# A change to a kernel

A Trainium2 kernel in raw Bass. Each change is traced through the code before it is run; then its result is given, and at the end why.

## The inputs

From the reference program:

~~~python
D_MODEL = 1024
BATCH = 1
SEQ = 256
DEPTH = 2
NORM_EPS = 1e-6
D_FF = 2816
CONV_CH = 1024
CONV_WIDTH = 31
SSM_D_INNER = 1024
SSM_HEAD_DIM = 64
SSM_HEADS = SSM_D_INNER // SSM_HEAD_DIM
SSM_GROUPS = 2
SSM_STATE = 128
SSM_CONV_WIDTH = 4
SSM_CHUNK = 128
SSM_XBC = SSM_D_INNER + 2 * SSM_GROUPS * SSM_STATE
HYB_IN_COLS = 2 * CONV_CH + SSM_D_INNER + SSM_XBC + SSM_HEADS
HYB_MIX_WIDTH = CONV_CH + SSM_D_INNER
ATTN_HEAD_DIM = 64
ATTN_HEADS = 8
DILATED_PATTERNS = ((128, 1), (512, 4), (2048, 16))
ATTN_GROUPS = len(DILATED_PATTERNS)
ATTN_BLOCK = 128
ATTN_QKV_COLS = 3 * ATTN_GROUPS * ATTN_HEADS * ATTN_HEAD_DIM
ATTN_OUT_WIDTH = ATTN_HEADS * ATTN_HEAD_DIM
N_EVEN = (DEPTH + 1) // 2
N_ODD = DEPTH // 2
CHUNK = 64
RET_HEADS = 4
RET_DK = 128
RET_DV = 256
RET_QK = RET_HEADS * RET_DK
RET_V = RET_HEADS * RET_DV
ROPE_BASE = 10000.0
HG_HEADS = 8
HG_DK = 128
HG_DV = 128
HG_K = HG_HEADS * HG_DK
HG_V = HG_HEADS * HG_DV
HG_BLOCK = 16
SWA_HQ = 16
SWA_HKV = 4
def setup_inputs(seed=0):
    out = dict(first_inputs(seed))
    for name, value in second_inputs(seed + 1).items():
        if name != "x":
            out[name + "_2"] = value
    return out
def setup_inputs(seed=0):
    import zlib
    import numpy as np
    out = dict(_drawn_inputs(seed))
    spreads = {}
    factors = {'conv_ln_b': 3.483, 'hgrn_norm_g_2': 22.355, 'swa_sinks_2': 44.22}
    for name, (base, spread) in spreads.items():
        noise = np.random.default_rng([zlib.crc32(name.encode()), seed]).standard_normal(out[name].shape)
        drawn = base * np.exp(spread * noise) if base else spread * noise
        out[name] = jnp.asarray(drawn.astype(out[name].dtype))
    for name, factor in factors.items():
        out[name] = (out[name] * factor).astype(out[name].dtype)
    return out
~~~

## The kernel

This version passes the check below. Parts that the changes do not touch are left out, as marked.

~~~python
from contextlib import ExitStack
import numpy as np
# ... lines 3 to 8 stand in the diff
AX = mybir.AxisListType
P = 128
T = 256
NT = T // P
D = 1024
KC = D // P
COLS = 512
FF = 2816
FFB = FF // 256
# ... lines 18 to 21 left out
RING = 4
RING2 = 2
# ... lines 24 to 59 left out
    at, off = {}, 0
    for name, v in shape_constants().items():
        at[name] = (off, v.shape[1])
# ... lines 63 to 76 left out
class Events:
    def __init__(self, nc, ctx, known):
        self.nc, self.ctx, self.known = nc, ctx, known
        self.seen, self.count, self.sems = {}, {}, {}
    def sem(self, name):
        if name not in self.sems:
            self.sems[name] = self.ctx.enter_context(self.nc.semaphore(name))
            self.count.setdefault(name, 0)
        return self.sems[name]
    def value(self, name, key):
        assert not self.known or (name, key) in self.known, (name, key)
        return self.known.get((name, key), 1)
    def mark(self, name, key, inc=1):
        self.sem(name)
        self.count[name] += inc
        assert (name, key) not in self.seen, (name, key)
        self.seen[(name, key)] = self.count[name]
        return inc
    def start(self, name, stage):
        self.sem(name)
        self.seen[(name, ("start", stage))] = self.count[name]
    def base(self, name, stage):
        assert not self.known or (name, ("start", stage)) in self.known, (name, stage)
        return self.known.get((name, ("start", stage)), 1)
def build(nc, a, out, consts, known):
    ctx = ExitStack()
    with ctx:
        ev = Events(nc, ctx, known)
        cat, ccols = const_layout()
        def sb(name, shape, dt=F32):
            return ctx.enter_context(nc.sbuf_tensor(name, shape, dt))
        w1 = sb("w1", [P, RING, 4096])
        w2 = sb("w2", [P, RING2, 2, D])
        con = sb("con", [P, ccols])
        h = sb("h", [P, NT, D])
        u = sb("u", [P, KC, T])
        rows = sb("rows", [P, 2, D])
# ... lines 114 to 120 stand in the diff
        def cst(name):
            o, n = cat[name]
            return con[:, o:o + n]
        def view(off, *shape):
            n = int(np.prod(shape))
            assert off + n <= ARENA, (off, shape)
            v = arena[:, off:off + n]
            if len(shape) == 2:
# ... lines 129 to 134 left out
        def split(x, n):
            return x.rearrange("p (a b) -> p a b", a=n)
        def pcol(name, row):
            o = stack_at(name) + row
            return par[:, o:o + 1]
        used = [0]
# ... lines 141 to 144 left out
        ssq, msq, rot, rsd = cols(8), cols(8), cols(8), cols(8)
# ... lines 146 to 154 left out
        pe, act, dve, pool, sp = nc.tensor, nc.scalar, nc.vector, nc.gpsimd, nc.sync
        sem = ev.sem
        at = ev.value
        mark = ev.mark
# ... lines 159 to 169 left out
        last_fill = {}
        def bank(b):
            return acc[:, b, :] if b < 4 else (duo, aux)[(b - 4) // 2][:, b % 2, :]
        def bank_full(b):
            return sem(f"bank_full{b}")
        def filled_at(b, key):
            return at(f"bank_full{b}", key)
        def fill(b, key):
            last_fill[b] = key
            return mark(f"bank_full{b}", key)
        def claim(*banks):
            for b in banks:
                if b in last_fill and known:
                    name, count = known[("read", b, last_fill[b])]
                    pe.wait_ge(sem(name), count)
        def was_read(b, key, name):
            ev.seen[("read", b, key)] = (name, ev.count[name])
# ... lines 187 to 190 left out
        ring_pe, ring_sp = {"w1": 0, "w2": 0}, {"w1": 0, "w2": 0}
        def arrived():
            n = ring_pe["w1"]
            ring_pe["w1"] += 1
            pe.wait_ge(sem(f"w1_landed{n % RING}"), 32 * (n // RING + 1))
            return w1[:, n % RING, :]
        def released(ring, n, name, count=None):
            ev.seen[("release", ring, n)] = (name, ev.count[name] if count is None else count)
        def released_last(name):
            released("w1", ring_pe["w1"] - 1, name)
        def slot_free(ring):
            n = ring_sp[ring] - (RING if ring == "w1" else RING2)
            if n >= 0 and known:
                name, count = known[("release", ring, n)]
                sp.wait_ge(sem(name), count)
        def load(*blocks):
            for parts in blocks:
# ... lines 208 to 210 left out
                for dst, src in parts(w1[:, n % RING, :]):
                    sp.dma_start(dst, src).then_inc(sem(f"w1_landed{n % RING}"), 16)
        def col_block(w, c0):
            def parts(slot):
                s = slot.rearrange("p (t n) -> p t n", n=COLS)
                src = w.rearrange("(t p) n -> p t n", p=P)
                return [(s[:, 4 * i:4 * i + 4, :], src[:, 4 * i:4 * i + 4, c0:c0 + COLS]) for i in range(2)]
            return parts
        def row_block(w, r0):
            def parts(slot):
                s = slot.rearrange("p (t n) -> p t n", n=D)
                src = w[r0:r0 + 4 * P, :].rearrange("(t p) n -> p t n", p=P)
                return [(s[:, 2 * i:2 * i + 2, :], src[:, 2 * i:2 * i + 2, :]) for i in range(2)]
            return parts
        def pe_cols_tm(src, key):
            slot = arrived().rearrange("p (t n) -> p t n", n=COLS)
            for t in range(NT):
# ... lines 228 to 231 left out
                m.then_inc(bank_full(4 + t), fill(4 + t, key))
            released_last("bank_full5")
        def pe_cols_fm(src, key):
            slot = arrived().rearrange("p (t n) -> p t n", n=COLS)
            for b in range(2):
# ... lines 237 to 242 left out
                m.then_inc(bank_full(4 + b), fill(4 + b, key))
            released_last("bank_full5")
        def pe_rows_acc(src, chunks, key):
            claim(0, 1, 2, 3)
            for blk in range(chunks // 4):
                slot = arrived().rearrange("p (t n) -> p t n", n=D)
                for t in range(NT):
                    for half in range(2):
# ... lines 251 to 255 left out
                        if kk == chunks - 1:
                            m.then_inc(bank_full(2 * t + half), fill(2 * t + half, key))
# ... lines 258 to 262 left out
        def pe_to_fm(src, chunks, key):
            for c in range(chunks):
                b = 6 + (c // 2) % 2
                if c % 2 == 0:
                    claim(b)
                for t in range(NT):
                    m = pe.transpose(bank(b)[:, (c % 2) * T + t * P:(c % 2) * T + (t + 1) * P],
                                     src[:, t, c * P:(c + 1) * P], cst("ident"))
                if c % 2:
                    m.then_inc(bank_full(b), fill(b, (key, c // 2)))
        def act_to_fm(dst, chunks, key, gain=None):
            for c in range(0, chunks, 2):
                b = 6 + (c // 2) % 2
                act.wait_ge(bank_full(b), filled_at(b, (key, c // 2)))
                if gain is None:
                    m = act.activation(dst[:, c:c + 2, :], split(bank(b), 2), ACT.Copy)
                else:
                    act.activation(dst[:, c, :], bank(b)[:, 0:T], ACT.Copy, scale=gain(c))
                    m = act.activation(dst[:, c + 1, :], bank(b)[:, T:2 * T], ACT.Copy, scale=gain(c + 1))
                m.then_inc(sem("fm_ready"), mark("fm_ready", (key, c // 2)))
                was_read(b, (key, c // 2), "fm_ready")
        def pe_fm_wait(key, chunks):
            pe.wait_ge(sem("fm_ready"), at("fm_ready", (key, chunks // 2 - 1)))
        def dve_mean(key, n, scale, eps):
            dve.wait_ge(sem("sumsq"), at("sumsq", key))
            dve.tensor_scalar(msq[:, 0:n], ssq[:, 0:n], scale, eps, ALU.mult, ALU.add)\
                .then_inc(sem("meansq"), mark("meansq", key))
        def act_root(key, n):
            act.wait_ge(sem("meansq"), at("meansq", key))
            act.activation(rot[:, 0:n], msq[:, 0:n], ACT.Sqrt).then_inc(sem("root"), mark("root", key))
        def dve_recip(key, n):
            dve.wait_ge(sem("root"), at("root", key))
            V(dve.reciprocal(rsd[:, 0:n], rot[:, 0:n]))
        hn = view(0, NT, D)
        junk = view(2048, NT, D)
        def pe_prenorm(key):
            pe.wait_ge(sem("normed"), at("normed", (key, 1)))
            pe_to_fm(hn, KC, key)
            pe_fm_wait(key, KC)
        def act_prenorm(key, row):
            act.wait_ge(sem("h_ready"), at("h_ready", key))
            for t in range(NT):
                m = act.activation(junk[:, t, :], h[:, t, :], ACT.Square, accum_out=ssq[:, t:t + 1])
            m.then_inc(sem("sumsq"), mark("sumsq", key))
            act_root(key, 2)
            act_to_fm(u, KC, key, gain=lambda c: pcol("norm_g", row * 8 + c))
        def dve_prenorm(key):
            dve_mean(key, 2, 1.0 / D, 1e-6)
            dve_recip(key, 2)
            for t in range(NT):
                dve.tensor_scalar(hn[:, t, :], h[:, t, :], rsd[:, t:t + 1], None, ALU.mult)\
                    .then_inc(sem("normed"), mark("normed", (key, t)))
# ... lines 315 to 320 left out
            m.then_inc(sem("sumsq"), mark("sumsq", key))
            act_root(key, 2)
        def dve_postnorm(key, factor, next_key):
            dve.wait_ge(sem("sumsq"), at("sumsq", key))
# ... lines 325 to 330 left out
            for t in range(NT):
                for half in range(2):
                    cut = slice(half * 512, (half + 1) * 512)
# ... lines 334 to 342 left out
            m.then_inc(sem("h_ready"), mark("h_ready", next_key))
        def dve_layernorm(key, with_acc, next_key):
            if with_acc == "experts":
                V(dve.scalar_tensor_tensor(out=h[:, :, :], in0=h[:, :, :], scalar=ALPHA, in1=ysum[:, :, :],
                                           op0=ALU.mult, op1=ALU.add))
                with dve.If(overflows(dve)):
                    dve_ffn("over", NE * MOEB, NE, True)
                    for t in range(NT):
                        for half in range(2):
                            dve.wait_ge(bank_full(2 * t + half), filled_at(2 * t + half, "over"))
                            cut = slice(half * 512, (half + 1) * 512)
# ... lines 354 to 356 left out
            elif with_acc:
                for t in range(NT):
                    for half in range(2):
                        dve.wait_ge(bank_full(2 * t + half), filled_at(2 * t + half, key))
                        cut = slice(half * 512, (half + 1) * 512)
# ... lines 362 to 366 left out
            else:
                dve.wait_ge(sem("h_ready"), at("h_ready", key))
# ... lines 369 to 382 left out
            m.then_inc(sem("h_ready"), mark("h_ready", next_key))
        def pool_rows(key, previous, gain, bias=None):
            if previous is not None:
                pool.wait_ge(sem("h_ready"), at("h_ready", previous))
            pool.dma_start(rows[:, 0, :], gain.partition_broadcast(P))\
                .then_inc(sem("rows_landed"), mark("rows_landed", key if bias is None else (key, 0), 16))
# ... lines 389 to 391 left out
        silu = view(4096, NT, 256)
        hid = view(4608, NT, 256)
        hidT = view(5120, 2, T)
        def loop_blocks(engine, total, body, step):
            trips = (total - 2) // body
            step(0, -1)
            step(0, 0)
            with engine.Fori(0, trips) as i:
                for j in range(1, body + 1):
                    step(i, j)
            for n in range(2 + trips * body, total):
                step(trips, n - 1 - trips * body)
        def pe_ffn(key, total, body):
            r1, r2 = ring_pe["w1"], ring_pe["w2"]
            hid0, hidT0 = ev.base("hidden_ready", key), ev.base("hidT_ready", key)
# ... lines 407 to 410 left out
            def up(i, j):
                n1 = r1 + 1 + j
                pe.wait_ge(sem(f"w1_landed{n1 % RING}"), 32 * (n1 // RING + 1) + 32 * (body // RING) * i)
                slot = w1[:, n1 % RING, :].rearrange("p (t n) -> p t n", n=COLS)
                for t in range(NT):
                    if j < 0:
                        claim(4 + t)
                    else:
                        pe.wait_ge(sem("hidden_ready"), hid0 + 2 * j + t + 1 + 2 * body * i)
                    for k in range(KC):
                        m = pe.matmul(bank(4 + t), u[:, k, t * P:(t + 1) * P], slot[:, k, :],
                                      start=(k == 0), stop=(k == KC - 1))
                    m.then_inc(bank_full(4 + t), 1)
            def turn(i, j):
                if j < 0:
                    claim(6)
                pe.wait_ge(sem("hidden_ready"), hid0 + 2 * (j + 2) + 2 * body * i)
                for c in range(2):
                    for t in range(NT):
                        m = pe.transpose(bank(6)[:, c * T + t * P:c * T + (t + 1) * P],
                                         hid[:, t, c * P:(c + 1) * P], cst("ident"))
                m.then_inc(bank_full(6), 1)
            def down(i, j, first=False, last=False):
                if first:
                    claim(0, 1, 2, 3)
                n2 = r2 + 1 + j
                pe.wait_ge(sem(f"w2_landed{n2 % RING2}"), 16 * (n2 // RING2 + 1) + 16 * (body // RING2) * i)
                pe.wait_ge(sem("hidT_ready"), hidT0 + j + 2 + body * i)
                for t in range(NT):
                    for half in range(2):
                        for c in range(2):
                            m = pe.matmul(acc[:, 2 * t + half, :], hidT[:, c, t * P:(t + 1) * P],
                                          w2[:, n2 % RING2, c, half * 512:(half + 1) * 512],
                                          start=(first and c == 0), stop=(last and c == 1),
                                          skip_group_check=True)
                        if last:
                            m.then_inc(bank_full(2 * t + half), fill(2 * t + half, key))
                if not last:
                    m.then_inc(sem("w2_used"), 1)
            def step(i, j):
                up(i, j)
                if j >= 0:
                    down(i, j - 1, first=(j == 0))
                turn(i, j)
            loop_blocks(pe, total, body, step)
            trips = (total - 2) // body
# ... lines 457 to 467 left out
        def act_ffn(key, total, body):
            full0 = [ev.base(f"bank_full{b}", key) for b in (4, 5, 6)]
            ev.start("silu_ready", key)
            ev.start("hidT_ready", key)
            def step(i, j):
                for t in range(NT):
                    act.wait_ge(bank_full(4 + t), full0[t] + 2 + j + body * i)
                    act.activation(silu[:, t, :], bank(4 + t)[:, 0:256], ACT.Silu)\
                       .then_inc(sem("silu_ready"), 1)
                act.wait_ge(bank_full(6), full0[2] + 2 + j + body * i)
                act.activation(hidT[:, :, :], split(bank(6), 2), ACT.Copy).then_inc(sem("hidT_ready"), 1)
# ... lines 479 to 482 left out
        def dve_ffn(key, total, body, moe):
            silu0 = ev.base("silu_ready", key)
            ev.start("hidden_ready", key)
            def step(i, j):
                for t in range(NT):
                    dve.wait_ge(sem("silu_ready"), silu0 + 2 * (1 + j) + t + 1 + 2 * body * i)
                    if moe:
                        e = (1 + j) % NE
                        m = dve.scalar_tensor_tensor(out=hid[:, t, :], in0=silu[:, t, :],
                                                     scalar=gates[:, t * NE + e:t * NE + e + 1],
                                                     in1=bank(4 + t)[:, 256:512], op0=ALU.mult, op1=ALU.mult)
                    else:
                        m = dve.tensor_tensor(hid[:, t, :], silu[:, t, :], bank(4 + t)[:, 256:512], ALU.mult)
                    m.then_inc(sem("hidden_ready"), 1)
            loop_blocks(dve, total, body, step)
            ev.count["hidden_ready"] += 2 * total
            for t in range(NT):
                was_read(4 + t, ("ffn", key), "hidden_ready")
        def sp_ffn(key, total, body, gate, up, down):
            r1, r2 = ring_sp["w1"], ring_sp["w2"]
            full5, used2 = ev.base("bank_full5", key), ev.base("w2_used", key)
            def step(i, n):
                n1, n2 = r1 + n, r2 + n
                if n < RING:
                    slot_free("w1")
                else:
                    sp.wait_ge(bank_full(5), full5 + n - RING + 1 + body * i)
                slot = w1[:, n1 % RING, :].rearrange("p (t n) -> p t n", n=COLS)
                for half, src in enumerate((gate(n, i), up(n, i))):
                    sp.dma_start(slot[:, :, half * 256:(half + 1) * 256], src)\
                      .then_inc(sem(f"w1_landed{n1 % RING}"), 16)
                if n < RING2:
# ... lines 515 to 520 stand in the diff
                ring_sp["w1"] += 1
                ring_sp["w2"] += 1
            trips = (total - RING) // body
            with sp.Fori(0, trips) as i:
                for n in range(RING, RING + body):
                    step(i, n)
            for n in range(RING + trips * body, total):
                step(trips, n - trips * body)
            ring_sp["w1"] = r1 + total
            ring_sp["w2"] = r2 + total
        def dense_sources(wg, wu, wd, body):
            g, uu = (x.rearrange("(t p) n -> p t n", p=P) for x in (wg, wu))
            d = wd.rearrange("(b c p) n -> b p c n", c=2, p=P)
            return (lambda n, i: g[:, :, bass.ds(256 * n + 256 * body * i, 256)],
                    lambda n, i: uu[:, :, bass.ds(256 * n + 256 * body * i, 256)],
                    lambda n, i: d[bass.ds(n + body * i, 1)].rearrange("b p c n -> p (b c) n"))
        def moe_sources(wg, wu, wd):
            def cols_of(w):
# ... lines 539 to 552 left out
        def pe_moe():
            r1, r2 = ring_pe["w1"], ring_pe["w2"]
# ... lines 555 to 569 left out
            def down(i, b):
                n2 = r2 + b
                pe.wait_ge(sem(f"w2_landed{n2 % RING2}"), 16 * (n2 // RING2 + 1) + 16 * (BODY // RING2) * i)
                pe.wait_ge(sem("moe_hidT"), BODY * i + b + 1)
                if b == MOEB:
                    pe.wait_ge(sem("moe_ye"), 4 * i + 2)
                for half in range(2):
                    for c in range(2):
                        m = pe.matmul(bank(half), mhidT[:, c, :], w2[:, n2 % RING2, c, half * 512:(half + 1) * 512],
                                      start=(b % MOEB == 0 and c == 0), stop=(b % MOEB == MOEB - 1 and c == 1),
                                      skip_group_check=True)
                m.then_inc(sem("moe_down"), 1)
# ... lines 582 to 590 left out
            with pe.Fori(0, NE // 2) as i:
                for b in range(BODY):
                    e, c = b // MOEB, b % MOEB
                    n1 = r1 + b
                    pe.wait_ge(sem(f"w1_landed{n1 % RING}"), 32 * (n1 // RING + 1) + 32 * (BODY // RING) * i)
# ... lines 596 to 598 left out
                    slot = w1[:, n1 % RING, :].rearrange("p (t n) -> p t n", n=COLS)
# ... lines 600 to 621 left out
        def act_moe():
            def moved(i, e):
# ... lines 624 to 628 left out
                act.activation(mWT[e % 2][:, :], bank(7)[:, 0:T], ACT.Copy).then_inc(sem("moe_moved"), 1)
# ... lines 630 to 635 left out
            with act.Fori(0, NE // 2) as i:
                for b in range(BODY):
                    act.wait_ge(sem("moe_up"), BODY * i + b + 1)
                    act.activation(msilu[:, :], bank(4)[:, 0:256], ACT.Silu).then_inc(sem("moe_silu"), 1)
# ... lines 640 to 642 left out
                    act.activation(mhidT[:, :, :], split(bank(6)[:, 0:256], 2), ACT.Copy).then_inc(sem("moe_hidT"), 1)
# ... lines 644 to 649 left out
        def dve_moe():
# ... lines 651 to 660 left out
            def add(i, e):
                for t in range(NT):
                    for half in range(2):
                        dve.wait_ge(sem("moe_scattered"), 8 * i + 4 * e + 2 * t + half + 1)
                        cut = slice(half * 512, (half + 1) * 512)
# ... lines 666 to 686 left out
        def sp_moe(wg, wu, wd):
            r1, r2 = ring_sp["w1"], ring_sp["w2"]
            g, uu = (x.rearrange("e (t p) n -> e p t n", p=P) for x in (wg, wu))
            d = wd.rearrange("e (b c p) n -> e b p c n", c=2, p=P)
            def step(i, n):
                e, c = n // MOEB, n % MOEB
                n1, n2 = r1 + n, r2 + n
                if n < RING:
                    slot_free("w1")
                else:
                    sp.wait_ge(sem("moe_up"), BODY * i + n - RING + 1)
                slot = w1[:, n1 % RING, :].rearrange("p (t n) -> p t n", n=COLS)
                for half, w in enumerate((g, uu)):
                    src = w[bass.ds(2 * i + e, 1)].rearrange("e p t n -> p (e t) n")[:, :, c * 256:(c + 1) * 256]
                    sp.dma_start(slot[:, :, half * 256:(half + 1) * 256], src)\
                      .then_inc(sem(f"w1_landed{n1 % RING}"), 16)
# ... lines 703 to 841 left out
            pe.wait_ge(sem("normed"), at("normed", ("A", "y", 1)))
# ... lines 843 to 906 left out
            m.then_inc(sem("sumsq"), mark("sumsq", ("A", "y")))
# ... lines 908 to 910 left out
            dve.wait_ge(sem("fm_ready"), at("fm_ready", (("mixA", "pre"), 3)))
# ... lines 912 to 1008 left out
                    .then_inc(sem("normed"), mark("normed", ("A", "y", t)))
# ... lines 1010 to 1207 left out
            m.then_inc(sem("sumsq"), mark("sumsq", (l, "ro")))
# ... lines 1209 to 1584 left out
        def pe_router():
# ... lines 1586 to 1590 left out
            m.then_inc(bank_full(4), fill(4, "router"))
# ... lines 1592 to 1598 left out
            pe.matmul(bank(5)[:, 2 * NE:3 * NE], cst("ones"), c1, start=False, stop=True)\
              .then_inc(bank_full(5), fill(5, "places"))
# ... lines 1601 to 1645 left out
        def act_start():
# ... lines 1647 to 1652 left out
            for name, n in STACK:
                v = a[name]
                v = v.rearrange({2: "a (c p) -> (a c) p", 3: "a b (c p) -> (a b c) p"}[len(v.shape)], p=P)
                row = 0
# ... lines 1657 to 1661 left out
            for dst, src in loads:
                act.dma_start(dst, src).then_inc(sem("start_loads"), 16)
# ... lines 1664 to 1674 left out
        def pe_start():
# ... lines 1676 to 1679 left out
            m.then_inc(bank_full(6), fill(6, "stack"))
        def dve_start():
            dve.wait_ge(sem("par"), at("par", 0))
            lb = stack_at("hgrn_lower_bounds_2")
            dve.tensor_tensor(lbd, par[:, lb + 8:lb + 16], par[:, lb:lb + 8], ALU.subtract)\
# ... lines 1685 to 1689 left out
            V(dve.tensor_tensor(lbA[:, 0:8], lb2[:, 0:8], lb1[:, 0:8], ALU.subtract))
            V(dve.tensor_tensor(lbC[:, 0:8], lb3[:, 0:8], lb1[:, 0:8], ALU.subtract))
            dve.wait_ge(sem("start_loads"), at("start_loads", 0))
            dve.tensor_copy(tmp1, lbA[:, 0:1]).then_inc(sem("h_ready"), mark("h_ready", ("ffn00", "pre")))
        FIRST = [("ffn00", 0, 0, 0.5), ("mixA", 0, 2, 1.0), ("ffn01", 0, 4, 0.5),
                 ("ffn10", 1, 0, 0.5), ("mixB", 1, 2, 1.0), ("ffn11", 1, 4, 0.5)]
        block = ctx.enter_context(nc.Block())
        def pe_h_to_fm(key):
            pe.wait_ge(sem("h_ready"), at("h_ready", key))
            pe_to_fm(h, KC, key)
            pe_fm_wait(key, KC)
        @block.tensor
# ... lines 1702 to 1723 stand in the diff
                        pe_ffn("over", NE * MOEB, NE)
        @block.scalar
# ... lines 1726 to 1738 stand in the diff
                act_to_fm(u, KC, ("h", l))
                act_retention(l)
# ... lines 1741 to 1750 stand in the diff
                        act_ffn("over", NE * MOEB, NE)
                act_root(("ff", l), 2)
        @block.vector
# ... lines 1754 to 1766 stand in the diff
                dve_retention(l)
                dve_hgrn(l)
# ... lines 1769 to 1775 stand in the diff
                    dve_moe()
                    dve_layernorm(("ff", 1), "experts", ("h", 2))
        @block.gpsimd
        def _(_e):
            prev = None
            for n, (key, layer, g, _) in enumerate(FIRST):
                pool_rows(key, prev, a["norm_g"][layer, g + 1])
                prev = (FIRST[n + 1][0], "pre") if n + 1 < len(FIRST) else "ln_in"
            pool_rows("ln_in", prev, a["ln_in_g_2"], a["ln_in_b_2"])
            prev = ("h", 0)
            for l in range(2):
                pool_rows(("mix", l), prev, a["ln_mix_g_2"][l], a["ln_mix_b_2"][l])
                pool_rows(("ff", l), ("f", l), a["ln_ffn_g_2"][l], a["ln_ffn_b_2"][l])
                prev = ("h", l + 1)
        @block.sync
        def _(_e):
            for key, layer, g, _ in FIRST:
                if key == "mixA":
                    w = a["hyb_w_in"][0]
                    sp.wait_ge(sem("h_ready"), at("h_ready", ("mixA", "pre")))
                    sp.dma_start(wdt[:, :, :], w[:, 4608:4624].rearrange("(t p) n -> p t n", p=P))\
                      .then_inc(sem("wdt_landed"), 16)
                    load(*[col_block(w, c) for _, _, c in KEYS_A])
                    load(*[col_block(w, 3072 + 512 * i) for i in range(3)])
                    load(*[col_block(w, 2048 + 512 * i) for i in range(2)])
                    load(*[row_block(a["hyb_w_out"][0], 512 * i) for i in range(4)])
                elif key == "mixB":
                    load(*[col_block(a["attn_w_qkv"][0], 512 * i) for i in range(9)])
# ... lines 1804 to 1810 stand in the diff
                    load(*[col_block(w, c) for c in starts])
                wcols(0, 512, 1024, 1536, 2048, 2560, 8704, 9216)
                load(*[row_block(a["ret_w_out_2"][l], 512 * i) for i in range(2)])
                wcols(3072, 3584, 4096, 4608, 5120, 5632, 6144, 6656, 9728, 10240)
                load(*[row_block(a["hgrn_w_out_2"][l], 512 * i) for i in range(2)])
                wcols(7168, 7680, 8192, 10752, 11264)
# ... lines 1817 to 1824 stand in the diff
                    with sp.If(overflows(sp)):
                        sp_ffn("over", NE * MOEB, NE, *moe_sources(*experts))
            sp.wait_ge(sem("h_ready"), at("h_ready", ("h", 2)))
            sp.dma_start(out[0].rearrange("(t p) d -> p t d", p=P), h[:, :, :]).then_inc(sem("stored"), 16)
            sp.wait_ge(sem("stored"), 16)
    return ev.seen
INS = ["x", "norm_g", "ffn_w1", "ffn_w2", "hyb_w_in", "conv_dw_w", "conv_dw_b", "conv_ln_g", "conv_ln_b",
       "ssm_conv_w", "ssm_conv_b", "ssm_dt_bias", "ssm_a_log", "ssm_d", "ssm_norm_g", "hyb_w_out", "attn_w_qkv",
       "attn_w_o", "ln_in_g_2", "ln_in_b_2", "w_in_2", "ret_w_out_2", "hgrn_lower_bounds_2", "hgrn_norm_g_2",
       "hgrn_w_out_2", "swa_sinks_2", "swa_w_out_2", "w_o_2", "ln_mix_g_2", "ln_mix_b_2", "ffn_w_gate_2",
       "ffn_w_up_2", "ffn_w_down_2", "moe_router_2", "moe_w_gate_2", "moe_w_up_2", "moe_w_down_2", "ln_ffn_g_2",
       "ln_ffn_b_2"]
def program(nc, shapes, known):
# ... lines 1838 to 1840 left out
    out = nc.dram_tensor("out_0_dram", (1, T, D), F32, kind="ExternalOutput").ap()
# ... lines 1842 to 1853 left out
~~~

## The check

Each version is built for the chip and then run in the instruction-level simulator with its race detector on. The run must end, and the outputs must be finite and agree with the reference within bounds. A version can fail by a data race, a semaphore race, a deadlock, NaN or inf, wrong values, a read of memory that it has not written, or a refusal by the build. The simulator fills memory that was never written with NaN and refuses most reads of bytes that still belong to an earlier tile. The race detector takes semaphore waits and drains, with what follows from them, as order. Queue order serves between TensorE's matmuls and transposes, except in the row-tile case below; on another engine it does not order a compute instruction's write after an earlier compute instruction's read, whatever the distance. It also counts as data races, when nothing orders them, two engines on one PSUM bank and 32-partition quadrant, reads included; two matmuls from different row tiles of one tiling mode into one bank and quadrant; and two Pool instructions in which different Q7 cores both read or both write the same 16 partitions, the cores being counted from each operand's start partition. A wait on an engine's compute instruction covers its earlier compute instructions. Most reads of SBUF or PSUM bytes last written under another tensor's name are refused, padding included.

## Change 1, to the kernel above

~~~diff
--- before.py
+++ after.py
@@ -3,6 +3,7 @@
 import concourse.bass as bass
 from concourse import mybir
 F32 = mybir.dt.float32
+F32R = mybir.dt.float32r
 U32 = mybir.dt.uint32
 ACT = mybir.ActivationFunctionType
 ALU = mybir.AluOpType
@@ -114,7 +115,15 @@
         par = sb("par", [P, STACKS * P])
         small = sb("small", [P, 512])
         ARENA = 21760
-        arena = sb("arena", [P, ARENA])
+        with nc.sbuf_tensor("arena", [P, ARENA], F32) as arena:
+            pass
+        sb("under_normed", [P, 2048])
+        ul = sb("u_low", [P, KC, T], F32R)
+        sb("under_hidden", [P, 1024])
+        hT = sb("hidden_T_split", [P, 2, 2, T], F32R)
+        uh = sb("u_high", [P, KC, T], F32R)
+        units = sb("weights_split", [P, 3, 2, 2048], F32R)
+        sb("arena_rest", [P, ARENA - 20480])
         acc = ctx.enter_context(nc.psum_tensor("acc", [P, 4, 512], F32))
         duo = ctx.enter_context(nc.psum_tensor("duo", [P, 2, 512], F32))
         aux = ctx.enter_context(nc.psum_tensor("aux", [P, 2, 512], F32))
@@ -515,6 +524,237 @@
                     slot_free("w2")
                 else:
                     sp.wait_ge(sem("w2_used"), used2 + n - RING2 + 1 + body * i)
+                sp.dma_start(w2[:, n2 % RING2, :, :], down(n, i)).then_inc(sem(f"w2_landed{n2 % RING2}"), 16)
+            for n in range(RING):
+                step(0, n)
+                ring_sp["w1"] += 1
+                ring_sp["w2"] += 1
+            trips = (total - RING) // body
+            with sp.Fori(0, trips) as i:
+                for n in range(RING, RING + body):
+                    step(i, n)
+            for n in range(RING + trips * body, total):
+                step(trips, n - trips * body)
+            ring_sp["w1"] = r1 + total
+            ring_sp["w2"] = r2 + total
+        ffn_rings = {}
+        def act_to_fm_split(key, gain=None):
+            for c in range(0, KC, 2):
+                b = 6 + (c // 2) % 2
+                act.wait_ge(bank_full(b), filled_at(b, (key, c // 2)))
+                if gain is None:
+                    m = act.activation(uh[:, c:c + 2, :], split(bank(b), 2), ACT.Copy)
+                else:
+                    act.activation(uh[:, c, :], bank(b)[:, 0:T], ACT.Copy, scale=gain(c))
+                    m = act.activation(uh[:, c + 1, :], bank(b)[:, T:2 * T], ACT.Copy, scale=gain(c + 1))
+                m.then_inc(sem("fm_high"), mark("fm_high", (key, c // 2)))
+        def dve_to_fm_split(key, gain=None):
+            for c in range(0, KC, 2):
+                b = 6 + (c // 2) % 2
+                dve.wait_ge(sem("fm_high"), at("fm_high", (key, c // 2)))
+                if gain is None:
+                    m = dve.tensor_tensor(ul[:, c:c + 2, :], split(bank(b), 2), uh[:, c:c + 2, :], ALU.subtract)
+                else:
+                    for x in range(2):
+                        m = dve.scalar_tensor_tensor(out=ul[:, c + x, :], in0=bank(b)[:, x * T:(x + 1) * T],
+                                                     scalar=gain(c + x), in1=uh[:, c + x, :],
+                                                     op0=ALU.mult, op1=ALU.subtract)
+                m.then_inc(sem("fm_ready"), mark("fm_ready", (key, c // 2)))
+                was_read(b, (key, c // 2), "fm_ready")
+        def products(bank_out, x_hi, x_lo, w_hi, w_lo, first, last):
+            pe.matmul(bank_out, x_hi, w_hi, start=first, stop=False, skip_group_check=True)
+            pe.matmul(bank_out, x_hi, w_lo, start=False, stop=False, skip_group_check=True)
+            return pe.matmul(bank_out, x_lo, w_hi, start=False, stop=last, skip_group_check=True)
+        def pe_dense(key, fm_key, total, body):
+            ffn_rings[key] = ring_pe["w1"], ring_pe["w2"]
+            split0 = [ev.base(f"unit_split{x}", key) for x in range(3)]
+            hid0, hidT0 = ev.base("hidden_ready", key), ev.base("hidT_ready", key)
+            for name in ("bank_full4", "bank_full5", "bank_full6", "unit_used0", "unit_used2"):
+                ev.start(name, key)
+            def up(i, j):
+                for x in range(2):
+                    pe.wait_ge(sem(f"unit_split{x}"), split0[x] + j + 2 + body * i)
+                    if j < 0:
+                        pe.wait_ge(sem("fm_ready"), at("fm_ready", (fm_key, 2 * x + 1)))
+                    whi, wlo = (units[:, x, y, :].rearrange("p (t n) -> p t n", n=COLS) for y in range(2))
+                    for t in range(NT):
+                        if x == 0 and j < 0:
+                            claim(4 + t)
+                        elif x == 0:
+                            pe.wait_ge(sem("hidden_ready"), hid0 + 2 * j + t + 1 + 2 * body * i)
+                        cut = slice(t * P, (t + 1) * P)
+                        for k in range(4):
+                            m = products(bank(4 + t), uh[:, 4 * x + k, cut], ul[:, 4 * x + k, cut],
+                                         whi[:, k, :], wlo[:, k, :], first=(x == 0 and k == 0),
+                                         last=(x == 1 and k == 3))
+                        if x == 1:
+                            m.then_inc(bank_full(4 + t), 1)
+                    if x == 0:
+                        m.then_inc(sem("unit_used0"), 1)
+            def turn(i, j):
+                if j < 0:
+                    claim(6)
+                pe.wait_ge(sem("hidden_ready"), hid0 + 2 * (j + 2) + 2 * body * i)
+                for c in range(2):
+                    for t in range(NT):
+                        m = pe.transpose(bank(6)[:, c * T + t * P:c * T + (t + 1) * P],
+                                         hid[:, t, c * P:(c + 1) * P], cst("ident"))
+                m.then_inc(bank_full(6), 1)
+            def down(i, j, first=False, last=False):
+                if first:
+                    claim(0, 1, 2, 3)
+                pe.wait_ge(sem("unit_split2"), split0[2] + j + 2 + body * i)
+                pe.wait_ge(sem("hidT_ready"), hidT0 + j + 2 + body * i)
+                whi, wlo = (units[:, 2, y, :].rearrange("p (t n) -> p t n", n=D) for y in range(2))
+                for t in range(NT):
+                    for half in range(2):
+                        cut, cols_of = slice(t * P, (t + 1) * P), slice(half * 512, (half + 1) * 512)
+                        for c in range(2):
+                            m = products(acc[:, 2 * t + half, :], hT[:, 0, c, cut], hT[:, 1, c, cut],
+                                         whi[:, c, cols_of], wlo[:, c, cols_of],
+                                         first=(first and c == 0), last=(last and c == 1))
+                        if last:
+                            m.then_inc(bank_full(2 * t + half), fill(2 * t + half, key))
+                if not last:
+                    m.then_inc(sem("unit_used2"), 1)
+            def step(i, j):
+                up(i, j)
+                if j >= 0:
+                    down(i, j - 1, first=(j == 0))
+                turn(i, j)
+            loop_blocks(pe, total, body, step)
+            trips = (total - 2) // body
+            down(trips, total - 2 - trips * body, last=True)
+            ring_pe["w1"] += total
+            ring_pe["w2"] += total
+            for b in (4, 5, 6):
+                ev.count[f"bank_full{b}"] += total
+                last_fill[b] = ("ffn", key)
+            ev.count["unit_used0"] += total
+            ev.count["unit_used2"] += total - 1
+        def act_unit(key, x, i, n, body):
+            r1, r2 = ffn_rings[key]
+            used = ("unit_used0", "bank_full5", "unit_used2")[x]
+            if x == 2:
+                n2 = r2 + n
+                act.wait_ge(sem(f"w2_landed{n2 % RING2}"), 16 * (n2 // RING2 + 1) + 16 * (body // RING2) * i)
+                src = w2[:, n2 % RING2, :, :].rearrange("p c n -> p (c n)")
+            else:
+                n1 = r1 + n
+                act.wait_ge(sem(f"w1_landed{n1 % RING}"), 32 * (n1 // RING + 1) + 32 * (body // RING) * i)
+                src = w1[:, n1 % RING, 2048 * x:2048 * (x + 1)]
+            if n > 0:
+                act.wait_ge(sem(used), ev.base(used, key) + n + body * i)
+            for piece in range(2):
+                cut = slice(1024 * piece, 1024 * (piece + 1))
+                act.activation(units[:, x, 0, cut], src[:, cut], ACT.Copy).then_inc(sem(f"unit_hi{x}"), 1)
+        def dve_unit(key, x, i, n, body, pieces=(0, 1)):
+            r1, r2 = ffn_rings[key]
+            if x == 2:
+                src = w2[:, (r2 + n) % RING2, :, :].rearrange("p c n -> p (c n)")
+            else:
+                src = w1[:, (r1 + n) % RING, 2048 * x:2048 * (x + 1)]
+            for piece in pieces:
+                cut = slice(1024 * piece, 1024 * (piece + 1))
+                dve.wait_ge(sem(f"unit_hi{x}"), ev.base(f"unit_hi{x}", key) + 2 * n + piece + 1 + 2 * body * i)
+                m = dve.tensor_tensor(units[:, x, 1, cut], src[:, cut], units[:, x, 0, cut], ALU.subtract)
+            if 1 in pieces:
+                m.then_inc(sem(f"unit_split{x}"), 1)
+        def is_last(i, j, total, body):
+            return isinstance(i, int) and 1 + j + body * i == total - 1
+        def act_dense(key, total, body):
+            full0 = [ev.base(f"bank_full{b}", key) for b in (4, 5, 6)]
+            ev.start("silu_ready", key)
+            ev.start("hidT_high", key)
+            def step(i, j):
+                more = not is_last(i, j, total, body)
+                if more:
+                    act_unit(key, 0, i, j + 2, body)
+                for t in range(NT):
+                    act.wait_ge(bank_full(4 + t), full0[t] + 2 + j + body * i)
+                    act.activation(silu[:, t, :], bank(4 + t)[:, 0:256], ACT.Silu)\
+                       .then_inc(sem("silu_ready"), 1)
+                if more:
+                    act_unit(key, 1, i, j + 2, body)
+                act.wait_ge(bank_full(6), full0[2] + 2 + j + body * i)
+                act.activation(hT[:, 0, :, :], split(bank(6), 2), ACT.Copy).then_inc(sem("hidT_high"), 1)
+                act_unit(key, 2, i, j + 1, body)
+            loop_blocks(act, total, body, step)
+            ev.count["silu_ready"] += 2 * total
+            ev.count["hidT_high"] += total
+            for x in range(3):
+                ev.count[f"unit_hi{x}"] += 2 * total
+        def dve_dense(key, total, body):
+            silu0, high0 = ev.base("silu_ready", key), ev.base("hidT_high", key)
+            ev.start("hidden_ready", key)
+            ev.start("hidT_ready", key)
+            def step(i, j):
+                more = not is_last(i, j, total, body)
+                if more:
+                    dve_unit(key, 0, i, j + 2, body)
+                for t in range(NT):
+                    dve.wait_ge(sem("silu_ready"), silu0 + 2 * (1 + j) + t + 1 + 2 * body * i)
+                    dve.tensor_tensor(hid[:, t, :], silu[:, t, :], bank(4 + t)[:, 256:512], ALU.mult)\
+                       .then_inc(sem("hidden_ready"), 1)
+                if more:
+                    dve_unit(key, 1, i, j + 2, body)
+                dve.wait_ge(sem("hidT_high"), high0 + 2 + j + body * i)
+                dve.tensor_tensor(hT[:, 1, :, :], split(bank(6), 2), hT[:, 0, :, :], ALU.subtract)\
+                   .then_inc(sem("hidT_ready"), 1)
+                dve_unit(key, 2, i, j + 1, body)
+            loop_blocks(dve, total, body, step)
+            ev.count["hidden_ready"] += 2 * total
+            ev.count["hidT_ready"] += total
+            r1, r2 = ffn_rings[key]
+            for n in range(total):
+                released("w1", r1 + n, "unit_split1", ev.count["unit_split1"] + n + 1)
+                released("w2", r2 + n, "unit_split2", ev.count["unit_split2"] + n + 1)
+            for x in range(3):
+                ev.count[f"unit_split{x}"] += total
+            for t in range(NT):
+                was_read(4 + t, ("ffn", key), "hidden_ready")
+            was_read(6, ("ffn", key), "hidT_ready")
+        def act_first_unit(key):
+            for x in range(3):
+                ev.start(f"unit_hi{x}", key)
+            act_unit(key, 0, 0, 0, 4)
+        def act_dense_prenorm(key, row):
+            act.wait_ge(sem("h_ready"), at("h_ready", (key, "pre")))
+            for t in range(NT):
+                m = act.activation(junk[:, t, :], h[:, t, :], ACT.Square, accum_out=ssq[:, t:t + 1])
+            m.then_inc(sem("sumsq"), mark("sumsq", (key, "pre")))
+            act_first_unit(key)
+            act_root((key, "pre"), 2)
+            act_to_fm_split((key, "pre"), gain=lambda c: pcol("norm_g", row * 8 + c))
+            act_unit(key, 1, 0, 0, 4)
+        def dve_dense_prenorm(key, row):
+            for x in range(3):
+                ev.start(f"unit_split{x}", key)
+            dve_mean((key, "pre"), 2, 1.0 / D, 1e-6)
+            dve_recip((key, "pre"), 2)
+            for t in range(NT):
+                dve.tensor_scalar(hn[:, t, :], h[:, t, :], rsd[:, t:t + 1], None, ALU.mult)\
+                    .then_inc(sem("normed"), mark("normed", ((key, "pre"), t)))
+            dve_unit(key, 0, 0, 0, 4)
+            dve_to_fm_split((key, "pre"), gain=lambda c: pcol("norm_g", row * 8 + c))
+            dve_unit(key, 1, 0, 0, 4)
+        def sp_dense(key, total, body, gate, up, down):
+            r1, r2 = ring_sp["w1"], ring_sp["w2"]
+            split1, split2 = ev.base("unit_split1", key), ev.base("unit_split2", key)
+            def step(i, n):
+                n1, n2 = r1 + n, r2 + n
+                if n < RING:
+                    slot_free("w1")
+                else:
+                    sp.wait_ge(sem("unit_split1"), split1 + n - RING + 1 + body * i)
+                slot = w1[:, n1 % RING, :].rearrange("p (t n) -> p t n", n=COLS)
+                for half, src in enumerate((gate(n, i), up(n, i))):
+                    sp.dma_start(slot[:, :, half * 256:(half + 1) * 256], src)\
+                      .then_inc(sem(f"w1_landed{n1 % RING}"), 16)
+                if n < RING2:
+                    slot_free("w2")
+                else:
+                    sp.wait_ge(sem("unit_split2"), split2 + n - RING2 + 1 + body * i)
                 sp.dma_start(w2[:, n2 % RING2, :, :], down(n, i)).then_inc(sem(f"w2_landed{n2 % RING2}"), 16)
             for n in range(RING):
                 step(0, n)
@@ -1702,22 +1942,27 @@
         def _(_e):
             pe_start()
             for key, layer, g, _ in FIRST:
-                pe_prenorm((key, "pre"))
                 if key == "mixA":
+                    pe_prenorm((key, "pre"))
                     pe_mixer_a()
                 elif key == "mixB":
+                    pe_prenorm((key, "pre"))
                     pe_mixer_b()
                 else:
-                    pe_ffn(key, FFB, 4)
+                    pe.wait_ge(sem("normed"), at("normed", ((key, "pre"), 1)))
+                    pe_to_fm(hn, KC, (key, "pre"))
+                    pe_dense(key, (key, "pre"), FFB, 4)
             for l in range(2):
                 pe_h_to_fm(("h", l))
                 pe_retention(l)
                 pe_hgrn(l)
                 pe_swa(l)
-                pe_h_to_fm(("f", l))
                 if l == 0:
-                    pe_ffn(("ff", 0), FFB, 4)
+                    pe.wait_ge(sem("h_ready"), at("h_ready", ("f", l)))
+                    pe_to_fm(h, KC, ("f", l))
+                    pe_dense(("ff", 0), ("f", l), FFB, 4)
                 else:
+                    pe_h_to_fm(("f", l))
                     pe_router()
                     pe_moe()
                     with pe.If(overflows(pe)):
@@ -1726,13 +1971,15 @@
         def _(_e):
             act_start()
             for key, layer, g, _ in FIRST:
-                act_prenorm((key, "pre"), 6 * layer + g)
                 if key == "mixA":
+                    act_prenorm((key, "pre"), 6 * layer + g)
                     act_mixer_a()
                 elif key == "mixB":
+                    act_prenorm((key, "pre"), 6 * layer + g)
                     act_mixer_b()
                 else:
-                    act_ffn(key, FFB, 4)
+                    act_dense_prenorm(key, 6 * layer + g)
+                    act_dense(key, FFB, 4)
                 act_postnorm(key)
             act_root("ln_in", 2)
             for l in range(2):
@@ -1741,10 +1988,13 @@
                 act_hgrn(l)
                 act_swa(l)
                 act_root(("mix", l), 2)
-                act_to_fm(u, KC, ("f", l))
                 if l == 0:
-                    act_ffn(("ff", 0), FFB, 4)
+                    act_first_unit(("ff", 0))
+                    act_to_fm_split(("f", l))
+                    act_unit(("ff", 0), 1, 0, 0, 4)
+                    act_dense(("ff", 0), FFB, 4)
                 else:
+                    act_to_fm(u, KC, ("f", l))
                     act_router()
                     act_moe()
                     with act.If(overflows(act)):
@@ -1754,13 +2004,15 @@
         def _(_e):
             dve_start()
             for n, (key, layer, g, factor) in enumerate(FIRST):
-                dve_prenorm((key, "pre"))
                 if key == "mixA":
+                    dve_prenorm((key, "pre"))
                     dve_mixer_a()
                 elif key == "mixB":
+                    dve_prenorm((key, "pre"))
                     dve_mixer_b()
                 else:
-                    dve_ffn(key, FFB, 4, False)
+                    dve_dense_prenorm(key, 6 * layer + g)
+                    dve_dense(key, FFB, 4)
                 dve_postnorm(key, factor, (FIRST[n + 1][0], "pre") if n + 1 < len(FIRST) else "ln_in")
             dve_layernorm("ln_in", False, ("h", 0))
             for l in range(2):
@@ -1769,7 +2021,12 @@
                 dve_swa(l)
                 dve_layernorm(("mix", l), True, ("f", l))
                 if l == 0:
-                    dve_ffn(("ff", 0), FFB, 4, False)
+                    for x in range(3):
+                        ev.start(f"unit_split{x}", ("ff", 0))
+                    dve_unit(("ff", 0), 0, 0, 0, 4)
+                    dve_to_fm_split(("f", 0))
+                    dve_unit(("ff", 0), 1, 0, 0, 4)
+                    dve_dense(("ff", 0), FFB, 4)
                     dve_layernorm(("ff", 0), True, ("h", 1))
                 else:
                     dve_router()
@@ -1804,7 +2061,7 @@
                     load(row_block(a["attn_w_o"][0], 0))
                 else:
                     w = a["ffn_w1"][layer, g // 4]
-                    sp_ffn(key, FFB, 4, *dense_sources(w[:, 0:FF], w[:, FF:2 * FF], a["ffn_w2"][layer, g // 4], 4))
+                    sp_dense(key, FFB, 4, *dense_sources(w[:, 0:FF], w[:, FF:2 * FF], a["ffn_w2"][layer, g // 4], 4))
             for l in range(2):
                 w = a["w_in_2"][l]
                 def wcols(*starts):
@@ -1817,8 +2074,8 @@
                 load(*[row_block(a["swa_w_out_2"][l], 512 * i) for i in range(2)])
                 load(*[row_block(a["w_o_2"][l], 512 * i) for i in range(2)])
                 if l == 0:
-                    sp_ffn(("ff", l), FFB, 4, *dense_sources(a["ffn_w_gate_2"][0], a["ffn_w_up_2"][0],
-                                                             a["ffn_w_down_2"][0], 4))
+                    sp_dense(("ff", l), FFB, 4, *dense_sources(a["ffn_w_gate_2"][0], a["ffn_w_up_2"][0],
+                                                               a["ffn_w_down_2"][0], 4))
                 else:
                     experts = a["moe_w_gate_2"][0], a["moe_w_up_2"][0], a["moe_w_down_2"][0]
                     sp_moe(*experts)
~~~

### Trace

1. The diff, hunk by hunk.
 - Adds F32R.
 - `arena` is opened and closed, then `under_normed`, `u_low`, `under_hidden`, `hidden_T_split`, `u_high`, `weights_split` and `arena_rest` are allocated in its place.
 - New helpers: `act_to_fm_split` (banks 6 and 7, semaphore `fm_high`), `dve_to_fm_split` (semaphore `fm_ready`), `products`, `pe_dense`, `act_unit`, `dve_unit`, `act_dense`, `dve_dense`, the prenorms and `sp_dense`. They use semaphores `unit_hi0..2`, `unit_split0..2`, `unit_used0`, `unit_used2` and `hidT_high`; `hidT_ready` moves to VectorE.
 - The five engine bodies call these for the five dense FFNs. mixA, mixB, the `h` passes, the router and the "over" FFN keep the old helpers.

2. Layout. Do the new tensors land where the old views expect? In fp32 words per partition: `under_normed` 0..2048 (`hn`), `u_low` 8*256 = 2048..4096 (over `junk`), `under_hidden` 4096..5120 (`silu`, `hid`), `hT` 2*2*256 = 5120..6144, `uh` 6144..8192, `units` 3*2*2048 = 8192..20480, rest 1280. The sum is 21760 = ARENA, so the footprint is unchanged. `junk` is written by ScalarE and never read as data. `ul` is written by VectorE only after `fm_high`, which ScalarE signals after its Square. `ul`, `uh`, `hT` and `units` are each written under their own names before TensorE reads them.

3. Unit counts, total 11, body 4. `loop_blocks` gives trips = 9//4 = 2: blocks 0 and 1, then 2..9 in the loop, then `step(2, 1)` = block 10. `is_last`: 1 + 1 + 8 = 10 is true there, so no unit 11 is fetched. The largest unit in the loop is j = 4, i = 1, n = 6 + 4 = 10. `act_unit` waits on `used` at base + n: for x = 0 and n = 1 that is one `unit_used0`, from `up` of block 0. Unit 2 at n = 10 needs ten `unit_used2`, and `down` of blocks 0..9 gives ten. These counts agree.

4. Is `units` protected? ScalarE rewrites the high half only after TensorE's `used`, and TensorE had waited for `unit_split{x}`, which VectorE raises after reading that half. VectorE's low half waits for `unit_hi{x}`, which follows the same `used`. `hT[:, 0]` is rewritten after the next `turn`, which TensorE issues after `down`; the wait on the transpose covers the earlier matmuls. Closed by `act.wait_ge(bank_full(6), full0[2] + 2 + j + body * i)`.

5. Banks. ScalarE reads bank 6 or 7 and raises `fm_high`; VectorE reads the same bank after that. In the loop VectorE reads bank 6 after `hidT_high`, and TensorE's next `turn` comes after `down`, which waits for `hidT_ready`. There is no collision in the intended order. This presumes that the numbers in the waits are the intended ones, which is the next question.

6. How does a wait get its number? `mark` does `self.count[name] += inc` and stores `self.seen[(name, key)] = self.count[name]`. That is a running count in the order in which the Python code calls `mark`, not in run order. The bodies are traced one whole engine at a time: `@block.tensor`, `@block.scalar`, `@block.vector`, `@block.gpsimd`, `@block.sync`. So a count is right at run time only if the increments counted in it are the ones that come first there, as when one engine does all the marks on a name, or when the marking order equals the run order.

7. Apply that to `fm_ready`. Old writer, on ScalarE, still present in `act_to_fm`: `m.then_inc(sem("fm_ready"), mark("fm_ready", (key, c // 2)))`. It is still called for the mixA and mixB prenorms, for `("h", 0)` and `("h", 1)`, and for `("f", 1)`. New writer, on VectorE, in `dve_to_fm_split`: the same line, for `ffn00`, `ffn01`, `ffn10`, `ffn11` and `("f", 0)`.
 ScalarE's body is traced first. mixA pre gets 1..4, or a little later if unseen mixer lines add calls. With mixB pre, h0, h1 and f1, ScalarE marks at least 5*4 = 20. VectorE's body starts from there: `(("ffn00", "pre"), 0)` gets at least 21, then 22, 23, 24. If the vector body were traced first, the four FFNs and `("f", 0)` would take 1..20 and mixA pre would start at 21, although only 8 increments precede its end. Neither order matches the interleaved run.

8. Run the start with these numbers. `ffn00` is first in FIRST. TensorE waits for `normed` and enters `pe_to_fm(hn, KC, ("ffn00", "pre"))`.
 c = 0, 1: bank 6 is filled and `bank_full6` raised. c = 2, 3: bank 7 is filled. c = 4: `claim(6)` looks up `known[("read", 6, (("ffn00", "pre"), 0))]`. VectorE's `was_read(b, (key, c // 2), "fm_ready")` recorded `("fm_ready", ev.count)`, at least 21. TensorE therefore waits for `fm_ready` to reach that count, at least 21.

9. Who can bring `fm_ready` to 21 at that moment? VectorE handles chunks 0 and 1 and raises it to 2. For chunk 2 it waits for `fm_high` of chunk 2. ScalarE, in `act_to_fm_split`, waits for `bank_full6` of chunk 2, which TensorE raises only after the blocked `claim(6)`. ScalarE's own `fm_ready` increments come in mixA, later in its in-order queue. SyncE only fills rings and GpSimd waits for `h_ready`. So `fm_ready` stays at 2 and the four parties wait for ever. No data decide this; it holds on every schedule.

10. Could something printed reset the numbers? `base` and `start` are not used for `fm_ready`, and `claim` and `at` take the recorded absolute count. In the two-pass build both passes trace in the same order, so the recorded values stay. The end of `program` is left out, but `Events` is printed and nothing in it orders marks by engine time.

11. `hidT_ready` has the same fault. `act_ffn("over", ...)` still does `ev.start("hidT_ready", key)` in ScalarE's body, which is traced before `dve_dense` starts its own keys. So the base for "over" omits the VectorE increments that come before it at run time. Those waits come much later than step 8.

12. Operand rules. VectorE reads at most one PSUM tensor per new instruction (`split(bank(b), 2)` or `bank(b)[...]`) beside an SBUF one, as the Trainium skill's PSUM page requires. Both matmul operands are F32R, and N = 512 fits one 2 KiB bank. The transposes keep F32 on both sides. The Trainium skill does not say more about float32r matmul operands, so some chance of a build refusal remains.

13. Weighing. The unit pipeline is consistent, but `fm_ready` is now counted by two engines while its numbers are given out in tracing order. The first unsatisfiable wait is TensorE's `claim(6)` at c = 4 of `ffn00`, before any FFN matmul. It stands ahead of the `hidT_ready` fault and of any race or wrong value. The forecast is a hang.

Verdict before the run: it deadlocks (chance of passing: 4 in 100).

### Result

The version deadlocked.

~~~text
DeadlockException: Deadlock detected!
simulate(): machine quiescent with 39 timeline(s) still parked — deadlock:
  core 0 I-10998: parked on SemWait { wait: SyncWait { sync_type: semaphore, id: 208, ant_name: Some("fm_high"), wait_mode: sem_ge_imm, wait_value: Some(3), wait_reg: None }, receive_overhead_ns: 7 }
  core 0 I-14591: parked on SemWait { wait: SyncWait { sync_type: semaphore, id: 153, ant_name: Some("h_ready"), wait_mode: sem_ge_imm, wait_value: Some(2), wait_reg: None }, receive_overhead_ns: 8 }
  core 0 I-14626: parked on SemWait { wait: SyncWait { sync_type: semaphore, id: 113, ant_name: Some("unit_split2"), wait_mode: sem_ge_imm, wait_value: Some(1), wait_reg: None }, receive_overhead_ns: 0 }
[cut]
~~~

## Trying a fix

Steps 7 to 9 found it: `fm_high` >= 3 is VectorE at chunk 2 of `ffn00`; `unit_split2` >= 1 and `h_ready` >= 2 lie downstream. The cut message omits `claim(6)`. VectorE needs its own counter; step 11's `hidT_ready` likewise.

~~~diff
--- before.py
+++ after.py
@@ -560,6 +560,6 @@
                                                      scalar=gain(c + x), in1=uh[:, c + x, :],
                                                      op0=ALU.mult, op1=ALU.subtract)
-                m.then_inc(sem("fm_ready"), mark("fm_ready", (key, c // 2)))
-                was_read(b, (key, c // 2), "fm_ready")
+                m.then_inc(sem("fm_split"), mark("fm_split", (key, c // 2)))
+                was_read(b, (key, c // 2), "fm_split")
         def products(bank_out, x_hi, x_lo, w_hi, w_lo, first, last):
             pe.matmul(bank_out, x_hi, w_hi, start=first, stop=False, skip_group_check=True)
@@ -569,5 +569,5 @@
             ffn_rings[key] = ring_pe["w1"], ring_pe["w2"]
             split0 = [ev.base(f"unit_split{x}", key) for x in range(3)]
-            hid0, hidT0 = ev.base("hidden_ready", key), ev.base("hidT_ready", key)
+            hid0, hidT0 = ev.base("hidden_ready", key), ev.base("hidT_split", key)
             for name in ("bank_full4", "bank_full5", "bank_full6", "unit_used0", "unit_used2"):
                 ev.start(name, key)
@@ -576,5 +576,5 @@
                     pe.wait_ge(sem(f"unit_split{x}"), split0[x] + j + 2 + body * i)
                     if j < 0:
-                        pe.wait_ge(sem("fm_ready"), at("fm_ready", (fm_key, 2 * x + 1)))
+                        pe.wait_ge(sem("fm_split"), at("fm_split", (fm_key, 2 * x + 1)))
                     whi, wlo = (units[:, x, y, :].rearrange("p (t n) -> p t n", n=COLS) for y in range(2))
                     for t in range(NT):
@@ -605,5 +605,5 @@
                     claim(0, 1, 2, 3)
                 pe.wait_ge(sem("unit_split2"), split0[2] + j + 2 + body * i)
-                pe.wait_ge(sem("hidT_ready"), hidT0 + j + 2 + body * i)
+                pe.wait_ge(sem("hidT_split"), hidT0 + j + 2 + body * i)
                 whi, wlo = (units[:, 2, y, :].rearrange("p (t n) -> p t n", n=D) for y in range(2))
                 for t in range(NT):
@@ -688,5 +688,5 @@
             silu0, high0 = ev.base("silu_ready", key), ev.base("hidT_high", key)
             ev.start("hidden_ready", key)
-            ev.start("hidT_ready", key)
+            ev.start("hidT_split", key)
             def step(i, j):
                 more = not is_last(i, j, total, body)
@@ -701,9 +701,9 @@
                 dve.wait_ge(sem("hidT_high"), high0 + 2 + j + body * i)
                 dve.tensor_tensor(hT[:, 1, :, :], split(bank(6), 2), hT[:, 0, :, :], ALU.subtract)\
-                   .then_inc(sem("hidT_ready"), 1)
+                   .then_inc(sem("hidT_split"), 1)
                 dve_unit(key, 2, i, j + 1, body)
             loop_blocks(dve, total, body, step)
             ev.count["hidden_ready"] += 2 * total
-            ev.count["hidT_ready"] += total
+            ev.count["hidT_split"] += total
             r1, r2 = ffn_rings[key]
             for n in range(total):
@@ -714,5 +714,5 @@
             for t in range(NT):
                 was_read(4 + t, ("ffn", key), "hidden_ready")
-            was_read(6, ("ffn", key), "hidT_ready")
+            was_read(6, ("ffn", key), "hidT_split")
         def act_first_unit(key):
             for x in range(3):
~~~

Each of the four names now has one incrementing engine, so tracing order equals run order: `claim(6)` at chunk 4 of `ffn00` asks for `fm_split` >= 1, which VectorE gives after chunks 0 and 1. Every printed producer and consumer is renamed together. Two more semaphores are needed, and left-out lines could use an old name. The FFN body has not run yet, so a race over the arena or a value error may still show. A pass is likelier than not. Chance of passing: 77 in 100.

The patched version passed the check.

The patched version passed the check; it was not run on a chip. That confirms that separate counters end the deadlock. The patch cures the fault, leaving each wait between the same engines and taking nothing from the change; the price is two more semaphore names. The `hidT_split` hunks were not tested alone. The forecast's "Each of the four names now has one incrementing engine" is shown for the printed lines only. Its "chunk 2" counts pairs of chunks, unlike its "chunk 4": VectorE's wait for `fm_high` >= 3 is at `c` = 4, the pair that TensorE's `claim(6)` holds up.

## Why change 1 failed

`mark` hands out totals in tracing order, one engine body after another. Such a total can serve as an absolute wait value only while the increments counted in it are the ones that come first at run time, as when one engine raises the name, or when tracing order equals run order. In the printed lines before the change, only ScalarE raised `fm_ready` and `hidT_ready`.

A chip would hang too: the Trainium skill's page on debugging hangs lists an unsatisfiable set of semaphore waits among the causes.

The trace in hindsight. The verdict before the run was right, and steps 6 to 9 decided it.

Step 1 is false in "The five engine bodies call these": the diff leaves GpSimd's body as it was, so four do. Step 9 is false in "the four parties wait for ever": the ring is three engines, TensorE, ScalarE and VectorE, and with SyncE and GpSimd five are named.

Step 7's at-least count allows for left-out mixer lines, but its "or a little later if unseen mixer lines add calls" is false for mixA pre, because ScalarE's `act_prenorm` there is traced before `act_mixer_a`. Step 11 names a second fault, which the patched version lacks through `hidT_split`; its effect was not run alone, and how far it shifts the dense bases rests on the left-out end of `act_ffn`. Step 4's "only after TensorE's `used`" is false for unit 0 of each FFN, where `if n > 0:` skips that wait. The failing run had already reached the simulator, so step 12's doubt about a build refusal is settled. Its remark on the skill's silence is too broad, because the PSUM page names float32r matmuls.

To carry over. When a change moves some increments of a semaphore to another engine while a helper on the first engine still marks it, check whether the wait values are counted in tracing order; if they are, and that order is not the run order of all the increments, give each engine its own semaphore name or count the waits in another way.
